# Reordered tail of the first layer norm and routing: last block's norm finish deferred, its halves swapped between engines, filler matmuls added before the last queue step

A Trainium2 kernel in Tile, reviewed for correctness before it was run.

## The reference

~~~python
import math
import jax, jax.numpy as jnp
from jax import lax
import numpy as np
D_MODEL = 1024
BATCH = 1
SEQ = 512
DEPTH = 1
A_HEADS = 8
A_LAT = 128
A_HEAD_DIM = 64
IDX_HEADS = 8
IDX_DIM = 64
TOPK_MAX = 256
B_HEADS = 8
B_KV_HEADS = 2
B_HEAD_DIM = 64
WINDOW = 128
BLOCK = 128
N_BUCKETS = 32
MAX_DISTANCE = 128
N_BIAS_HEADS = A_HEADS + B_HEADS
N_GROUPS = 4
EXPERTS_PER_GROUP = 8
N_EXPERTS = N_GROUPS * EXPERTS_PER_GROUP
EXPERT_TOPK = 2
D_EXPERT = 256
ALPHA = (2 * DEPTH) ** 0.25
BETA = (8 * DEPTH) ** -0.25
LN_EPS = 1e-5
RMS_EPS = 1e-6
IN_WIDTHS = (A_HEADS * A_LAT, A_LAT, IDX_HEADS * IDX_DIM, IDX_DIM, IDX_HEADS,
             B_HEADS * B_HEAD_DIM, B_KV_HEADS * B_HEAD_DIM, B_KV_HEADS * B_HEAD_DIM, D_MODEL, D_MODEL)
IN_WIDTH = (A_HEADS * A_LAT + A_LAT + IDX_HEADS * IDX_DIM + IDX_DIM + IDX_HEADS
            + B_HEADS * B_HEAD_DIM + 2 * B_KV_HEADS * B_HEAD_DIM + 2 * D_MODEL)
kernel_name = "hybrid_dsa_swa_sink_hmoe_deepnorm"
def _split_points():
    return [int(v) for v in np.cumsum(IN_WIDTHS)[:-1]]
def layer_norm(x, g, b):
    xf = x.astype(jnp.float32)
    mu = xf.mean(-1, keepdims=True)
    var = jnp.square(xf - mu).mean(-1, keepdims=True)
    return ((xf - mu) * lax.rsqrt(var + LN_EPS) * g.astype(jnp.float32) + b.astype(jnp.float32)).astype(x.dtype)
def rms_norm(x, g):
    xf = x.astype(jnp.float32)
    ms = jnp.square(xf).mean(-1, keepdims=True)
    return (xf * lax.rsqrt(ms + RMS_EPS) * g.astype(jnp.float32)).astype(x.dtype)
def t5_bucket(dist):
    n = jnp.maximum(dist, 0)
    max_exact = N_BUCKETS // 2
    nf = jnp.maximum(n, 1).astype(jnp.float32)
    large = max_exact + (jnp.log(nf / max_exact) / math.log(MAX_DISTANCE / max_exact)
                         * (N_BUCKETS - max_exact)).astype(jnp.int32)
    large = jnp.minimum(large, N_BUCKETS - 1)
    return jnp.where(n < max_exact, n, large).astype(jnp.int32)
def dsa_branch(q_lat, c_kv, q_idx, k_idx, w_idx, w_uv, bias_tab):
    bsz, L = c_kv.shape[:2]
    k_sel = min(TOPK_MAX, L // 4)
    n_blk = L // BLOCK
    key_pos = jnp.arange(L, dtype=jnp.int32)
    idx_scale = IDX_DIM ** -0.5
    w_scale = IDX_HEADS ** -0.5
    att_scale = A_LAT ** -0.5
    bias_a = bias_tab[:, :A_HEADS]
    gather = jax.vmap(lambda kv_b, i_b: kv_b[i_b])
    def to_blocks(a):
        return jnp.moveaxis(a.reshape((bsz, n_blk, BLOCK) + a.shape[2:]), 1, 0)
    def one_block(args):
        blk, qa, qi, wi = args
        q_pos = blk * BLOCK + jnp.arange(BLOCK, dtype=jnp.int32)
        s = jnp.einsum('bthd,bsd->bths', qi, k_idx) * idx_scale
        score = jnp.einsum('bths,bth->bts', jax.nn.relu(s), wi * w_scale).astype(jnp.float32)
        causal = key_pos[None, :] <= q_pos[:, None]
        score = jnp.where(causal[None], score, -jnp.inf)
        _, sel = lax.top_k(score, k_sel)
        kv = gather(c_kv, sel)
        dist = q_pos[None, :, None] - sel
        valid = dist >= 0
        bias = jnp.moveaxis(bias_a[t5_bucket(dist)], -1, 2).astype(jnp.float32)
        logits = jnp.einsum('bthc,btkc->bthk', qa, kv).astype(jnp.float32) * att_scale + bias
        logits = jnp.where(valid[:, :, None, :], logits, -jnp.inf)
        p = jax.nn.softmax(logits, axis=-1).astype(kv.dtype)
        o = jnp.einsum('bthk,btkc->bthc', p, kv)
        return jnp.einsum('bthc,hcd->bthd', o, w_uv)
    out = lax.map(one_block, (jnp.arange(n_blk, dtype=jnp.int32), to_blocks(q_lat),
                              to_blocks(q_idx), to_blocks(w_idx)))
    return jnp.moveaxis(out, 0, 1).reshape(bsz, L, A_HEADS * A_HEAD_DIM)
def swa_branch(q, k, v, sinks, bias_tab):
    bsz, L = q.shape[:2]
    n_blk = L // BLOCK
    grp = B_HEADS // B_KV_HEADS
    qb = q.reshape(bsz, n_blk, BLOCK, B_KV_HEADS, grp, B_HEAD_DIM)
    def band(a):
        a = jnp.pad(a, ((0, 0), (BLOCK, 0), (0, 0), (0, 0)))
        a = a.reshape(bsz, n_blk + 1, BLOCK, B_KV_HEADS, B_HEAD_DIM)
        return jnp.concatenate([a[:, :-1], a[:, 1:]], axis=2)
    kb, vb = band(k), band(v)
    t_loc = jnp.arange(BLOCK, dtype=jnp.int32)[:, None]
    s_loc = jnp.arange(2 * BLOCK, dtype=jnp.int32)[None, :]
    dist = t_loc + BLOCK - s_loc
    in_window = (dist >= 0) & (dist < WINDOW)
    blk_ids = jnp.arange(n_blk, dtype=jnp.int32)[:, None, None]
    mask = in_window[None] & ((blk_ids > 0) | (s_loc >= BLOCK)[None])
    bias = bias_tab[:, A_HEADS:][t5_bucket(dist)].astype(jnp.float32)
    bias = jnp.transpose(bias, (2, 0, 1)).reshape(B_KV_HEADS, grp, BLOCK, 2 * BLOCK)
    logits = jnp.einsum('bntkgd,bnskd->bnkgts', qb, kb).astype(jnp.float32) * (B_HEAD_DIM ** -0.5) + bias
    logits = jnp.where(mask[None, :, None, None], logits, -jnp.inf)
    sink = sinks.astype(jnp.float32).reshape(1, 1, B_KV_HEADS, grp, 1, 1)
    m = jnp.maximum(logits.max(-1, keepdims=True), sink)
    p = jnp.exp(logits - m)
    p = (p / (p.sum(-1, keepdims=True) + jnp.exp(sink - m))).astype(v.dtype)
    o = jnp.einsum('bnkgts,bnskd->bntkgd', p, vb)
    return o.reshape(bsz, L, B_HEADS * B_HEAD_DIM)
def hier_moe(x, w_group, b_group, w_router, b_router, w_gate, w_up, w_down):
    bsz, L, d = x.shape
    xt = x.reshape(-1, d)
    g_logits = (xt @ w_group).astype(jnp.float32) + b_group.astype(jnp.float32)
    g_prob = jax.nn.softmax(g_logits, axis=-1)
    g_sel = jnp.argmax(g_logits, axis=-1).astype(jnp.int32)
    g_w = jnp.take_along_axis(g_prob, g_sel[:, None], axis=-1)
    e_logits = ((xt @ w_router).astype(jnp.float32) + b_router.astype(jnp.float32))
    e_logits = e_logits.reshape(-1, N_GROUPS, EXPERTS_PER_GROUP)
    e_logits = jnp.take_along_axis(e_logits, g_sel[:, None, None], axis=1)[:, 0]
    e_prob = jax.nn.softmax(e_logits, axis=-1)
    top_p, top_i = lax.top_k(e_prob, EXPERT_TOPK)
    top_w = g_w * top_p / top_p.sum(-1, keepdims=True)
    expert_id = g_sel[:, None] * EXPERTS_PER_GROUP + top_i
    combine = (jax.nn.one_hot(expert_id, N_EXPERTS, dtype=jnp.float32) * top_w[..., None]).sum(1)
    combine = combine.astype(x.dtype)
    out = jnp.zeros_like(xt)
    for e in range(N_EXPERTS):
        h = jax.nn.silu(xt @ w_gate[e]) * (xt @ w_up[e])
        out = out + combine[:, e:e + 1] * (h @ w_down[e])
    return out.reshape(bsz, L, d)
def setup_inputs(seed: int = 0) -> dict:
    key = jax.random.key(seed)
    ks = jax.random.split(key, 20)
    f32 = jnp.float32
    def nrm(k, shape, scale):
        return jax.random.normal(k, shape, f32) * scale
    a_width = A_HEADS * A_HEAD_DIM
    b_width = B_HEADS * B_HEAD_DIM
    return {
        "x": nrm(ks[0], (BATCH, SEQ, D_MODEL), 1.0),
        "w_in": nrm(ks[1], (DEPTH, D_MODEL, IN_WIDTH), D_MODEL ** -0.5),
        "kv_norm_g": 1.0 + nrm(ks[2], (DEPTH, A_LAT), 0.02),
        "w_uv": nrm(ks[3], (DEPTH, A_HEADS, A_LAT, A_HEAD_DIM), A_LAT ** -0.5),
        "w_branch_a": nrm(ks[4], (DEPTH, a_width, D_MODEL), a_width ** -0.5),
        "sinks": nrm(ks[5], (DEPTH, B_HEADS), 0.5),
        "w_branch_b": nrm(ks[6], (DEPTH, b_width, D_MODEL), b_width ** -0.5),
        "w_out": nrm(ks[7], (DEPTH, D_MODEL, D_MODEL), BETA * D_MODEL ** -0.5),
        "rel_bias": nrm(ks[8], (N_BUCKETS, N_BIAS_HEADS), 0.5),
        "ln1_g": 1.0 + nrm(ks[9], (DEPTH, D_MODEL), 0.02),
        "ln1_b": nrm(ks[10], (DEPTH, D_MODEL), 0.02),
        "w_group": nrm(ks[11], (DEPTH, D_MODEL, N_GROUPS), D_MODEL ** -0.5),
        "b_group": nrm(ks[12], (DEPTH, N_GROUPS), 0.01),
        "w_router": nrm(ks[13], (DEPTH, D_MODEL, N_EXPERTS), D_MODEL ** -0.5),
        "b_router": nrm(ks[14], (DEPTH, N_EXPERTS), 0.01),
        "w_gate": nrm(ks[15], (DEPTH, N_EXPERTS, D_MODEL, D_EXPERT), D_MODEL ** -0.5),
        "w_up": nrm(ks[16], (DEPTH, N_EXPERTS, D_MODEL, D_EXPERT), D_MODEL ** -0.5),
        "w_down": nrm(ks[17], (DEPTH, N_EXPERTS, D_EXPERT, D_MODEL), BETA * D_EXPERT ** -0.5),
        "ln2_g": 1.0 + nrm(ks[18], (DEPTH, D_MODEL), 0.02),
        "ln2_b": nrm(ks[19], (DEPTH, D_MODEL), 0.02),
    }
def reference(x, w_in, kv_norm_g, w_uv, w_branch_a, sinks, w_branch_b, w_out, rel_bias,
              ln1_g, ln1_b, w_group, b_group, w_router, b_router, w_gate, w_up, w_down,
              ln2_g, ln2_b):
    bsz, L, _ = x.shape
    splits = _split_points()
    for layer in range(DEPTH):
        proj = x @ w_in[layer]
        (q_lat, c_kv, q_idx, k_idx, w_idx, q_b, k_b, v_b, gate_a, gate_b) = jnp.split(proj, splits, axis=-1)
        c_kv = rms_norm(c_kv, kv_norm_g[layer])
        y_a = dsa_branch(q_lat.reshape(bsz, L, A_HEADS, A_LAT), c_kv,
                         q_idx.reshape(bsz, L, IDX_HEADS, IDX_DIM), k_idx, w_idx,
                         w_uv[layer], rel_bias)
        y_b = swa_branch(q_b.reshape(bsz, L, B_HEADS, B_HEAD_DIM),
                         k_b.reshape(bsz, L, B_KV_HEADS, B_HEAD_DIM),
                         v_b.reshape(bsz, L, B_KV_HEADS, B_HEAD_DIM),
                         sinks[layer], rel_bias)
        merged = (jax.nn.sigmoid(gate_a) * (y_a @ w_branch_a[layer])
                  + jax.nn.sigmoid(gate_b) * (y_b @ w_branch_b[layer]))
        x = layer_norm(ALPHA * x + merged @ w_out[layer], ln1_g[layer], ln1_b[layer])
        ffn = hier_moe(x, w_group[layer], b_group[layer], w_router[layer], b_router[layer],
                       w_gate[layer], w_up[layer], w_down[layer])
        x = layer_norm(ALPHA * x + ffn, ln2_g[layer], ln2_b[layer])
    return x
_drawn_inputs = setup_inputs
def setup_inputs(seed=0):
    import zlib
    import numpy as np
    out = dict(_drawn_inputs(seed))
    spreads = {}
    factors = {'kv_norm_g': 8.0,
     'sinks': 161.165,
     'b_group': 18.506,
     'b_router': 23.113,
     'ln2_g': 24.559,
     'ln2_b': 24.033,
     'w_branch_b': 3.843}
    for name, (base, spread) in spreads.items():
        noise = np.random.default_rng([zlib.crc32(name.encode()), seed]).standard_normal(out[name].shape)
        drawn = base * np.exp(spread * noise) if base else spread * noise
        out[name] = __import__('jax').numpy.asarray(drawn.astype(out[name].dtype))
    for name, factor in factors.items():
        out[name] = (out[name] * factor).astype(out[name].dtype)
    return out
~~~

## The kernel before

This version passed the check below.

Parts that the change does not touch are left out, as marked.

~~~python
import functools
import math
from contextlib import ExitStack
import concourse.bass as bass
import concourse.tile as tile
from concourse import mybir
from concourse.masks import make_identity
from concourse._compat import with_exitstack
F32 = mybir.dt.float32
F32R = mybir.dt.float32r
BF16 = mybir.dt.bfloat16
I32 = mybir.dt.int32
AF = mybir.ActivationFunctionType
ALU = mybir.AluOpType
AX = mybir.AxisListType
PSUM = bass.MemoryType.PSUM
DRAM = bass.MemoryType.DRAM
P = 128
D = 1024
T = 512
NB = 4
KC = 8
NE = 32
CAP = 64
NEG = -float(2.0 ** 100)
GONE = -3.0e38
ALPHA = 2.0 ** 0.25
LN_EPS = 1e-5
RMS_EPS = 1e-6
PAGES = 22
WARM = 14
CUT2 = (768, 768, 832, 832)
DEV_E = 1
ST_SPLIT = 0
OV_AT = 8
LAST_K = 0
PIN_N = 15
PZ_PRE = 2
ACT_STATS = (0, 1, 2, 3)
SQ_PRE = 3
CEN_ON = 1
CEN = {3: 0}
KEEP = ('tensor', 'scalar', 'vector', 'gpsimd')
SP_PRE = 1
PIN_A = 1
DUMMY = 1
G2_AT = 4
BR_AT = (5, 7)
BR_AHEAD = 2
AHEAD_B = 2
PREP_AT = {6: (0,), 7: (1,)}
QU_AT = (2, 0)
FI_AT = (2, 0)
TU_AT = 3
PQ = 2
PIN_S = ()
PA_AT = 6
SILU = 1
TR_FIRST = 1
NO_AT = 6
FG_K = {}
F_A = 4
F_B = 3
F_C = 12
CUT1 = 512
KEEP1 = 15
KEEP1_E = ('tensor', 'scalar', 'vector')
HEAD = 4
LAST_N = (0, 1, 1, 2, 1, 2, 1, 0)
P_TR = 0
P_UP = 0
P_TH = 0
P_DN = 1
P_CO = 1
PRE = [3, 6]
WO_PRE = {9: 10, 15: 17}
WO_LAST = 18
HOLD = 1
ORDER = ["k", "i0", "i1", "i2", "i3", "t0", "t1", "t2", "t3", "K", "b0", "g0", "b1", "g1", "b2", "g2", "b3", "g3",
         "q0", "q1", "q2", "q3", "g4", "q4", "g5", "q5", "g6", "q6", "g7", "q7"] + [f"g{i}" for i in range(8, 16)]
TILES = [n for n in ORDER if n[0] != "t"]
SWA_AT = "g3"
FB = (0, 2, 2, 2)
FG = (3, 3, 3)
SWA_FILL = (2, 2, 2)
TK = (1, 2)
class Engine:
    def __init__(self, tc, engine):
        self.tc, self.engine, self.kept = tc, engine, False
    def __getattr__(self, name):
        f = getattr(self.engine, name)
        if not self.kept:
            return f
        def kept(*a, **k):
            i = f(*a, **k)
            self.tc.keep_in_program_order(i)
            return i
        return kept
class Engines:
    def __init__(self, tc):
        self.nc = tc.nc
        self.tensor, self.scalar, self.vector, self.gpsimd = (Engine(tc, e) for e in (tc.nc.tensor, tc.nc.scalar,
                                                                                      tc.nc.vector, tc.nc.gpsimd))
    def keep(self, on, *names):
        for n in names:
# ... lines 106 to 109 left out
def block_kernel(ctx: ExitStack, tc: tile.TileContext, xT, x, w_tm, w_in, w_uv, w_br, w_out, relb, oh,
                 kv_g, sinks, ln1_g, ln1_b, ln1_t, w_rt, b_rt, w_up, w_dn, ln2_g, ln2_b, out):
    nc = Engines(tc)
    const = ctx.enter_context(tc.tile_pool(name="const", bufs=1))
    dram = ctx.enter_context(tc.tile_pool(name="dram", bufs=1, space=DRAM))
    psum = ctx.enter_context(tc.tile_pool(name="psum", bufs=1, space=PSUM))
    front = ExitStack()
    half = {"pool": front.enter_context(tc.tile_pool(name="psumf", bufs=1, space=PSUM)), "joint": False}
    small = ctx.enter_context(tc.tile_pool(name="small", bufs=4))
    pages = ctx.enter_context(tc.tile_pool(name="pages", bufs=1))
    def bank(tag, bufs, pool=None):
        return (pool or psum).tile([P, 512], F32, name=tag, tag=tag, bufs=bufs)
    def front_bank(tag):
        return bank("qt", 4, half["pool"]) if half["joint"] else bank(tag, 2, half["pool"])
    def mm_bank():
        return bank("mm", 2)
    def qk_bank():
# ... lines 127 to 131 left out
    def page(dt, name):
        return pages.tile([P, 2048], dt, name=name, tag="pg", bufs=PAGES)
    def temp(dt, name, tag="ms"):
        return pages.tile([P, 512], dt, name=name, tag=tag, bufs={"ms": 4, "pt": 5}[tag])
    pin = tc.keep_in_program_order
    def bcast(src, n):
        return bass.AP(tensor=src.tensor, offset=src.offset, ap=[[0, P], [1, n]])
# ... lines 139 to 141 left out
    def mm3(o, a, b, start, stop):
        nc.tensor.matmul(o, a[0], b[0], start=start, stop=False)
        nc.tensor.matmul(o, a[0], b[1], start=False, stop=False)
        nc.tensor.matmul(o, a[1], b[0], start=False, stop=stop)
    raws, tiles = {}, {}
    at = {"load": 0, "split": 0}
    def w_load_upto(n):
        while at["load"] < min(n, len(TILES) // 2):
            i = at["load"]
            raws[i] = page(F32, "wraw")
            if i == 0:
                nc.sync.dma_start(raws[i][:, 0:1024], w_in[i][:, 0:1024])
            else:
                nc.sync.dma_start(raws[i], w_in[i])
            at["load"] += 1
    def w_split_upto(n):
# ... lines 158 to 167 left out
    def stream():
        for i, name in enumerate(ORDER):
            if name[0] == "t":
                ts = slice(int(name[1]) * P, (int(name[1]) + 1) * P)
                o = mm_bank()[:, 0:256]
                for k in range(KC):
                    mm3(o, (xhl[k][0][:, ts], xhl[k][1][:, ts]), (tmhv[:, k], tmlv[:, k]), k == 0, k == KC - 1)
# ... lines 175 to 182 left out
            t0 = P if name[0] == "i" else 0
            o = mm_bank()[:, :T - t0]
            for k in range(KC):
                mm3(o, (hi[:, k], lo[:, k]), (xhl[k][0][:, t0:], xhl[k][1][:, t0:]), k == 0, k == KC - 1)
# ... lines 187 to 189 left out
        for j in range(AHEAD_B):
            yield from branch_part(j, 1)
    steps = stream()
    done = set()
    def fill(n):
        for _ in range(n):
            done.add(next(steps, None))
    def need(name):
        while name not in done:
            fill(1)
    iot = const.tile([P, T], F32, name="iot")
    nc.gpsimd.iota(iot, pattern=[[1, T]], base=1, channel_multiplier=0, allow_small_or_imprecise_dtypes=True)
    part1 = const.tile([P, 1], F32, name="part1")
    nc.gpsimd.iota(part1, pattern=[[0, 1]], base=1, channel_multiplier=1, allow_small_or_imprecise_dtypes=True)
    before = const.tile([P, P], BF16, name="before")
    nc.vector.tensor_scalar(before, iot[:, 0:P], part1, None, op0=ALU.is_gt)
    ones = const.tile([P, P], BF16, name="ones")
    nc.vector.memset(ones, 1.0)
    rank4 = const.tile([P, 4], F32, name="rank4")
    nc.vector.tensor_scalar(rank4, iot[:, 0:4], -1.0, 5.0, op0=ALU.mult, op1=ALU.add)
    info = const.tile([P, NB, 16, 5], BF16, name="info")
    nc.vector.tensor_copy(info[:, :, :, 0:1], part1[:, None, None, :].to_broadcast([P, NB, 16, 1]))
    for b in range(NB):
        nc.vector.memset(info[:, b, :, 1:2], float(b))
    ident = const.tile([P, P], F32, name="ident")
    make_identity(nc, ident)
    identr = const.tile([P, P], F32R, name="identr")
    nc.vector.tensor_copy(identr, ident)
    tri = const.tile([P, P], F32, name="tri")
    nc.gpsimd.memset(tri, 0.0)
    nc.gpsimd.affine_select(out=tri, in_=tri, pattern=[[-1, P]], compare_op=ALU.is_ge, fill=NEG, base=0,
                            channel_multiplier=1)
    warm = temp(BF16, "warm")
    nc.vector.memset(warm, 0.0)
    relx = small.tile([33, 16], F32, name="relx", bufs=1)
    nc.vector.memset(relx[32:33], NEG)
    ohp = page(F32, "ohp")
    rows = ohp[:, 1024:2048]
    dra = dram.tile([8, 640], F32, name="dra")
    drb = dram.tile([8, 384], F32, name="drb")
    ska = dram.tile([8, P, 256], F32, name="ska")
    skb = dram.tile([8, P, 512], F32, name="skb")
    w_load_upto(1)
    xr = [page(F32, "xraw") for _ in range(2)]
    for q in range(2):
        for s in range(2):
            c = slice(s * 1024, (s + 1) * 1024)
            nc.sync.dma_start(xr[q][:, c], xT[q][:, c])
    nc.sync.dma_start(raws[0][:, 1024:2048], w_in[0][:, 1024:2048])
    w_load_upto(2)
    wup = bank("mm", 2)
    for i in range(WARM):
        nc.tensor.matmul(wup, warm[:, 0:P], warm, start=True, stop=True)
    w_split_upto(1)
    for q in range(2):
        xh = page(F32R, "xh")
        xl = page(F32R, "xl")
        for s in range(2):
            c = slice(s * 1024, (s + 1) * 1024)
            split(xr[q][:, c], xh[:, c], xl[:, c])
        for k in range(4):
            xhl.append((xh[:, k * T:(k + 1) * T], xl[:, k * T:(k + 1) * T]))
    kvg = const.tile([P, P], F32, name="kvg")
    nc.sync.dma_start(kvg, bcast(kv_g, P))
    snk = const.tile([P, 8], F32, name="snk")
    nc.sync.dma_start(snk, bcast(sinks, 8))
    tmraw = page(F32, "tmraw")
    nc.sync.dma_start(tmraw, w_tm)
    nc.sync.dma_start(relx[0:32], relb)
    nc.sync.dma_start(ohp[0:33, 0:1024], oh)
    pgV = page(F32, "pgV")
    ckv = pgV[:, 0:512].rearrange("p (b c) -> p b c", b=NB)
    vb = pgV[:, 512:1024].rearrange("p (b c) -> p b c", b=NB)
    widx = const.tile([P, NB, 8], F32, name="widx")
    def stack_heads(src_ps, n, scale, h, dst):
        for s in range(2):
# ... lines 266 to 268 left out
            nc.vector.scalar_tensor_tensor(t[64:128], src, scale, t[0:64].bitcast(F32), op0=ALU.mult,
                                           op1=ALU.subtract)
    def stack_keys(src, t, s):
        a, b = (slice(z * 64, (z + 1) * 64) for z in (s, 1 - s))
        nc.scalar.activation(t[a, 0], src, AF.Copy)
        nc.vector.tensor_sub(t[a, 1], src, t[a, 0].bitcast(F32))
        nc.sync.dma_start(t[b].bitcast(F32), t[a].bitcast(F32))
    pgA = page(F32R, "pgA")
    pgB = page(F32R, "pgB")
# ... lines 278 to 289 left out
    ms4 = small.tile([P, NB], F32, name="ms4", bufs=1)
# ... lines 291 to 298 left out
    post["k"] = post_k
    post["i"] = lambda i, ps: stack_heads(ps, 384, 1.0, i, qs)
    post["t"] = post_t
    def bias_rows():
        for a, n, h in ((640, 384, 8), (0, 512, 0), (512, 128, 0)):
            pr = qk_bank()
            nc.tensor.matmul(pr[0:8, 0:n], relx[:, h:h + 8], ohp[0:33, a:a + n], start=True, stop=True)
            nc.vector.tensor_copy(rows[0:8, a:a + n], pr[0:8, 0:n])
        for dr, a, cols, n, sk in ((drb, 640, 384, 256, ska), (dra, 0, 640, 512, skb)):
            nc.gpsimd.dma_start(dr, rows[0:8, a:a + cols])
            nc.gpsimd.dma_start(sk, bass.AP(tensor=dr.tensor, offset=dr.offset + P - 1,
                                            ap=[[cols, 8], [-1, P], [1, n]]))
    need("i0")
# ... lines 312 to 317 left out
    def index_score(b, h):
# ... lines 319 to 322 left out
        lh = qs[h // 4][:, c:c + P]
        nc.tensor.matmul(ps[:, :n], lh, kidx[:, 0, :n], start=True, stop=False)
        nc.tensor.matmul(ps[:, :n], lh, kidx[:, 1, :n], start=False, stop=True)
        rl = temp(F32, "rl")
        nc.scalar.activation(rl[:, :n], ps[:, :n], AF.Relu, scale=0.125)
# ... lines 328 to 343 left out
    def topk_steps():
        for b in range(1, NB):
            acc = score[b]
            for r in range(16):
                mx = small.tile([P, 8], F32, name="mx8")
                pin(nc.vector.max(out=mx, in_=acc))
                yield 1
                pin(nc.vector.match_replace(out=acc, in_to_replace=mx, in_values=acc, imm_value=GONE))
                yield 1
            pin(nc.vector.tensor_scalar(msk[b], acc, -2.0e38, NEG, op0=ALU.is_gt, op1=ALU.mult))
            yield 1
    tk = topk_steps()
# ... lines 356 to 404 left out
    def swa_logits(b):
        n = P if b == 0 else 2 * P
        per = 512 // n
        m8 = small.tile([P, 8], F32, name="m8")
        Ls = []
        pgL = page(F32, "Lb")
        for c in range(8 // per):
            psq = qk_bank()
            L = pgL[:, c * 512:(c + 1) * 512]
# ... lines 414 to 428 left out
    def swa_probs(b, Ls, m8):
        s8 = small.tile([P, 8], F32, name="s8a")
        nm = small.tile([P, 8], F32, name="nm")
        nc.vector.tensor_scalar(nm, m8, -1.0, None, op0=ALU.mult)
        se = small.tile([P, 8], F32, name="se")
# ... lines 434 to 491 left out
    def dsa_logits(h):
# ... lines 493 to 495 left out
        m4 = small.tile([P, 4], F32, name="ma4")
# ... lines 497 to 511 left out
        s4 = small.tile([P, 4], F32, name="sa4")
        nm = small.tile([P, 4], F32, name="nma")
# ... lines 514 to 555 left out
    def dsa_up(i):
        pu = pv_bank()
        for s in range(2):
            nc.tensor.matmul(pu[s * 64:(s + 1) * 64], wuv[:, 2 * i + s], oTs[2 * i + s], start=True, stop=True)
        nc.scalar.activation(yah[:, i], pu, AF.Copy)
        nc.vector.tensor_sub(yal[:, i], pu, yah[:, i].bitcast(F32))
    braws, bhls, merged = {}, {}, []
    def br_load(i):
        braws[i] = page(F32, "braw")
        nc.sync.dma_start(braws[i], w_br[i])
    def br_prep(j):
        if j < 8:
            if j // 2 not in braws:
                br_load(j // 2)
            bhl = page(F32R, "bhl")
# ... lines 571 to 574 left out
    def branch_part(j, r):
        if j not in bhls:
            br_prep(j)
        bv = bhls[j]
        pb = mm_bank() if r else qk_bank()
        for k in range(4):
            mm3(pb, (bv[:, 0, r, k], bv[:, 1, r, k]), (ys[r][0][:, k], ys[r][1][:, k]), k == 0, k == 3)
# ... lines 582 to 605 left out
    def wo_load(i):
        woraw[i] = page(F32, "woraw")
        nc.sync.dma_start(woraw[i], w_out[i])
    def wo_prep(i):
        hi, lo = page(F32R, "woh"), page(F32R, "wol")
        raw = woraw.pop(i)
        for z in range(2):
            c = slice(z * 1024, (z + 1) * 1024)
            split(raw[:, c], hi[:, c], lo[:, c])
        for k in range(KC):
# ... lines 616 to 620 left out
    loaded = {"n": 0}
    def load_pieces(n, start=nc.sync.dma_start):
        for e, q in pieces[loaded["n"]:n]:
            t = page(F32, "wexp")
# ... lines 625 to 627 left out
            else:
                start(t, w_dn[e])
                dns[e] = t
        loaded["n"] = max(n, loaded["n"])
    sel = const.tile([P, NB, NE], BF16, name="sel")
    wts = const.tile([P, NB, NE], F32, name="wts")
    key = const.tile([P, NB, NE], F32, name="key")
    lgt = const.tile([P, NB, 36], F32, name="lgt")
    lgm = const.tile([P, NB, NE], F32, name="lgm")
    tops = const.tile([P, 2, NB], F32, name="tops")
    wrt = const.tile([P, KC, 36], F32, name="wrt")
    nc.sync.dma_start(wrt, w_rt.rearrange("p (k c) -> p k c", k=KC))
    ln1c = const.tile([P, 2, KC], F32, name="ln1c")
    nc.sync.dma_start(ln1c, ln1_t.rearrange("p (z k) -> p z k", z=2))
    cst = const.tile([P, 2, 36], F32, name="cst")
    def route_consts():
        brt = temp(F32, "brt")[:, 0:36]
        nc.sync.dma_start(brt, bcast(b_rt, 36))
        bw = temp(F32, "bw")[:, 0:KC * 36].rearrange("p (k c) -> p k c", k=KC)
        nc.vector.tensor_tensor(bw, wrt, ln1c[:, 1, :, None].to_broadcast([P, KC, 36]), ALU.mult)
# ... lines 648 to 653 left out
        pc = qk_bank()
        nc.tensor.matmul(pc[:, 0:72], one, sums, start=True, stop=True)
        nc.vector.tensor_copy(cst[:, 0], pc[:, 0:36])
        nc.vector.tensor_add(cst[:, 1], pc[:, 36:72], brt)
    def branch(j):
        for i in range(j, min(j + BR_AHEAD, 7) + 1):
            if i not in bhls:
                br_prep(i)
        for r in (1, 0):
            if (j, r) not in us:
                for _ in branch_part(j, r):
                    pass
        bhls.pop(j)
        u = [us.pop((j, r)) for r in range(2)]
        nc.gpsimd.tensor_add(u[0], u[0], u[1])
        if j == 0:
            merged.extend(page(F32R, "merged") for _ in range(NB))
        for b in range(NB):
            src = u[0][:, b * P:(b + 1) * P]
            hi, lo = (merged[b][:, z * D + j * P:z * D + (j + 1) * P] for z in range(2))
            nc.scalar.activation(hi, src, AF.Copy, scale=0.5)
            nc.vector.scalar_tensor_tensor(lo, src, 0.5, hi.bitcast(F32), op0=ALU.mult, op1=ALU.subtract)
    for j in range(8):
        branch(j)
        if j == 1:
            route_consts()
            wo_load(0)
        if j == 3:
            wo_prep(0)
            wo_load(1)
        if j == 5:
            wo_prep(1)
            load_pieces(PRE[0])
    accs = [page(F32, "acc") for _ in range(2)]
    acc = [accs[b // 2][:, (b % 2) * D:(b % 2 + 1) * D] for b in range(NB)]
    for q in range(2):
        nc.sync.dma_start(accs[q].rearrange("p (b d) -> p b d", b=2),
                          x.rearrange("(b p) d -> p b d", p=P)[:, 2 * q:2 * q + 2])
    wo_load(2)
    g1 = page(F32, "ln1")
    nc.sync.dma_start(g1[:, 0:D], bcast(ln1_g, D))
    nc.sync.dma_start(g1[:, D:2 * D], bcast(ln1_b, D))
    load_pieces(PRE[1])
    def stats(z, st, q):
        nc.vector.bn_stats(st[:, q], z[:, q * T:(q + 1) * T])
    def scaled(z, a, s, w, op0, op1, cut):
        c = slice(0, cut)
        nc.vector.scalar_tensor_tensor(z[:, c], a[:, c], s, w[:, c], op0=op0, op1=op1)
    def others(z, a, rs, sh, g, cut):
        if cut == D:
            return
        c = slice(cut, D)
        nc.scalar.activation(z[:, c], a[:, c], AF.Identity, scale=rs, bias=sh)
        nc.gpsimd.tensor_mul(z[:, c], z[:, c], g[:, 0:D][:, c])
        nc.gpsimd.tensor_add(z[:, c], z[:, c], g[:, D:2 * D][:, c])
    eps = const.tile([P, 2], F32, name="eps")
    one = const.tile([P, 1], F32, name="one1")
    nc.vector.memset(eps[:, 0:1], LN_EPS)
    nc.vector.memset(eps[:, 1:2], LN_EPS / ALPHA ** 2)
    plg = qk_bank()[:, 0:NB * 36].rearrange("p (b c) -> p b c", b=NB)
    xts = {}
    def router_turn(b, q):
        tp = tr_bank()
        for k in range(2):
            c = (q * 2 + k) * P
            nc.tensor.transpose(tp[:, k * P:(k + 1) * P], acc[b][:, c:c + P], ident)
        xt = temp(F32, "x1T")
        nc.scalar.activation(xt[:, 0:256], tp[:, 0:256], AF.Copy)
        xts[b, q] = xt
    def router_part(b, q):
        xt = xts.pop((b, q))
        for k in range(2):
            nc.tensor.matmul(plg[:, b], xt[:, k * P:(k + 1) * P], wrt[:, q * 2 + k],
                             start=(b == 0 and q == 0 and k == 0), stop=(q == 3 and k == 1), skip_group_check=True)
    def normed(b):
        mv = small.tile([P, 2], F32, name="mv")
        rs = small.tile([P, 1], F32, name="rs")
        r = small.tile([P, 4], F32, name="rr", bufs=2)
        mx = small.tile([P, 16], F32, name="mx16", bufs=2)
        z = acc[b]
        nc.vector.bn_aggr(mv, sts[b])
        nc.scalar.activation(rs, mv[:, 1:2], AF.Sqrt, bias=eps[:, 0:1])
        nc.vector.tensor_scalar(r[:, 0:1], mv[:, 0:1], -1.0, None, op0=ALU.mult)
        scaled(z, z, mv[:, 0:1], g1[:, 0:D], ALU.subtract, ALU.mult, CUT1)
        nc.vector.memset(mx[:, 8:16], -GONE)
        nc.vector.reciprocal(rs, rs)
        nc.vector.tensor_mul(r[:, 2:3], r[:, 0:1], rs)
        others(z, z, rs, r[:, 2:3], g1, CUT1)
        lg = lgt[:, b]
        nc.vector.scalar_tensor_tensor(lg, cst[:, 0], r[:, 0:1], plg[:, b], op0=ALU.mult, op1=ALU.add)
        nc.vector.scalar_tensor_tensor(lg, lg, rs, cst[:, 1], op0=ALU.mult, op1=ALU.add)
        gm = tops[:, 0, b:b + 1]
        nc.vector.tensor_reduce(gm, lg[:, 0:4], axis=AX.X, op=ALU.max)
        gv = small.tile([P, 4], F32, name="gv", bufs=2)
        nc.vector.scalar_tensor_tensor(gv, lg[:, 0:4], gm, rank4, op0=ALU.is_equal, op1=ALU.mult)
        nc.vector.tensor_reduce(r[:, 1:2], gv, axis=AX.X, op=ALU.max)
        nc.vector.tensor_scalar(gv, gv, r[:, 1:2], NEG, op0=ALU.is_lt, op1=ALU.mult)
        nc.vector.tensor_tensor(lgm[:, b].rearrange("p (g e) -> p g e", g=4),
                                lg[:, 4:36].rearrange("p (g e) -> p g e", g=4),
                                gv[:, :, None].to_broadcast([P, 4, 8]), ALU.add)
        nc.vector.max(out=mx[:, 0:8], in_=lgm[:, b])
        nc.vector.tensor_copy(mx[:, 8:10], mx[:, 0:2])
        s32 = small.tile([P, NE], F32, name="s32", bufs=2)
        nc.vector.match_replace(out=s32, in_to_replace=mx[:, 8:16], in_values=lgm[:, b], imm_value=GONE)
        nc.vector.tensor_scalar(sel[:, b], s32, -2.0e38, None, op0=ALU.is_lt)
        scaled(z, z, rs, g1[:, D:2 * D], ALU.mult, ALU.add, CUT1)
        nc.gpsimd.dma_start(x1d[b * P:(b + 1) * P], z)
        nc.vector.tensor_copy(tops[:, 1, b:b + 1], mx[:, 0:1])
    def queue(b):
        pp = qk_bank()
        for bb in range(b):
            nc.tensor.matmul(pp[:, 0:NE], ones, sel[:, bb], start=(bb == 0), stop=False)
        nc.tensor.matmul(pp[:, 0:NE], before, sel[:, b], start=(b == 0), stop=True)
        nc.vector.scalar_tensor_tensor(key[:, b], pp[:, 0:NE], 1.0, sel[:, b], op0=ALU.add, op1=ALU.mult)
    def route_weights():
        eg = small.tile([P, NB, 4], F32, name="eg", bufs=1)
        nc.vector.tensor_tensor(eg, lgt[:, :, 0:4], tops[:, 0, :, None].to_broadcast([P, NB, 4]), ALU.subtract)
        nc.scalar.activation(eg, eg, AF.Exp)
        nc.vector.tensor_tensor(wts, lgm, tops[:, 1, :, None].to_broadcast([P, NB, NE]), ALU.subtract)
        nc.scalar.activation(wts, wts, AF.Exp)
        if SILU:
            nc.scalar.activation(one, wts[:, 0, 0:1], AF.Silu)
        r = small.tile([P, 2, NB], F32, name="wr", bufs=1)
        nc.vector.tensor_reduce(r[:, 0], eg, axis=AX.X, op=ALU.add)
        nc.vector.tensor_mul(wts, wts, sel)
        nc.vector.tensor_reduce(r[:, 1], wts, axis=AX.X, op=ALU.add)
        nc.vector.scalar_tensor_tensor(r[:, 0], r[:, 0], ALPHA, r[:, 1], op0=ALU.mult, op1=ALU.mult)
        nc.vector.reciprocal(r[:, 0], r[:, 0])
        nc.vector.tensor_tensor(wts, wts, r[:, 0, :, None].to_broadcast([P, NB, NE]), ALU.mult)
        wp = small.tile([P, NB, 16], F32, name="wp", bufs=1)
        nc.vector.tensor_add(wp, wts[:, :, 0:16], wts[:, :, 16:32])
        for c in range(3):
            nc.vector.tensor_copy(info[:, :, :, 2 + c], wp)
            if c < 2:
                nc.vector.tensor_sub(wp, wp, info[:, :, :, 2 + c])
    tok = const.tile([P, 16], F32, name="tok")
    wsl = const.tile([P, 16], F32, name="wsl")
    idx = const.tile([P, 16], I32, name="idx")
    def slots(i0, i1, weighted=True):
        pi = qk_bank()
        v = small.tile([P, 2, 8], F32, name="sl", bufs=2)
        c = slice(i0, i1)
        Gs = []
        def collect(a, n):
            for i, G in enumerate(Gs):
                for b in range(NB):
                    nc.tensor.matmul(pi[:, i * 8 + a:i * 8 + n], G[:, b], info[:, b, i0 + i, a:n], start=(b == 0),
                                     stop=(b == NB - 1))
            nc.vector.tensor_copy(v[:, :, a:n], pi[:, 0:16].rearrange("p (i c) -> p i c", c=8)[:, :, a:n])
# ... lines 803 to 805 left out
        for i in range(i0, i1):
            G = temp(BF16, "G")[:, 0:T].rearrange("p (b s) -> p b s", b=NB)
# ... lines 808 to 818 left out
        else:
            return lambda: (collect(2, 5), weights())
    x1d = dram.tile([T, D], F32, name="x1d")
    first = [pv_bank(), pv_bank()]
    def places_of(i, b, G=None):
        G = temp(F32, "G1")[:, 0:P] if G is None else G
# ... lines 825 to 828 left out
    def first_gather(b):
        G = places_of(0, b)
        def part(k):
            nc.tensor.matmul(first[k // 4][:, (k % 4) * P:(k % 4 + 1) * P], acc[b][:, k * P:(k + 1) * P], G,
                             start=(b == 0 and k % 4 == 0), stop=(b == NB - 1 and k % 4 == 3), skip_group_check=True)
        return [functools.partial(part, k) for k in range(KC)]
    def run(parts, n):
        for _ in range(n):
            if parts:
                parts.pop(0)()
    sts = [small.tile([P, 2, 6], F32, name="st") for _ in range(NB)]
    units = [(q, b) for q in range(2) for b in range(NB)] + [(q, b) for b in range(NB) for q in (2, 3)]
    due = {}
    def later(n, k, f, *args):
        due.setdefault((n, k), []).append((f, args))
    fg = []
    for n, (q, b) in enumerate(units):
        if n == KEEP1:
            nc.keep(True, *KEEP1_E)
        if n in (4, 6):
            wo_prep(n // 2)
        cs = slice(q * 256, (q + 1) * 256)
        ps = mm_bank()[:, 0:256]
        later(n + 1, TU_AT if q == 3 else 7, router_turn, b, q)
        later(n + (1 if q == 3 else PQ), PA_AT, router_part, b, q)
        if q == 3:
            later(n + 1, NO_AT, normed, b)
            later(n + 1 + QU_AT[0], QU_AT[1], queue, b)
            later(n + 1 + FI_AT[0], FI_AT[1], lambda b: fg.extend(first_gather(b)), b)
        for k in range(KC):
            ks = slice(k * P, (k + 1) * P)
            mm3(ps, (merged[b][:, ks], merged[b][:, D:][:, ks]), wo[q, k], k == 0, k == KC - 1)
            for f, args in due.pop((n, k), ()):
                f(*args)
            if k in FG_K.get(n, ()):
                run(fg, 1)
        nc.vector.scalar_tensor_tensor(acc[b][:, cs], acc[b][:, cs], ALPHA, ps, op0=ALU.mult, op1=ALU.add)
        if q % 2:
            stats(acc[b], sts[b], q // 2)
        if n == 1:
            wo_load(3)
        if n in WO_PRE:
            load_pieces(WO_PRE[n])
    b = NB - 1
    rest_of = [f for key in sorted(due) for f in due[key] if f[1][0] < b or f[1] == (b, 2)]
    run(fg, F_A)
    router_turn(b, 3)
    for f, args in rest_of:
        f(*args)
    run(fg, F_B)
    router_part(b, 3)
    normed(b)
    if HOLD == 1:
        load_pieces(WO_LAST, lambda *a: pin(nc.gpsimd.dma_start(*a)))
    elif HOLD == 2:
        load_pieces(WO_LAST, nc.scalar.dma_start)
    else:
        load_pieces(WO_LAST)
    run(fg, F_C)
    queue(b)
    run(fg, KC * NB)
    run(first_gather(b), KC)
    nc.keep(False, *KEEP1_E)
    front.close()
    half["pool"], half["joint"] = ctx.enter_context(tc.tile_pool(name="psumb", bufs=1, space=PSUM)), True
    gathers = []
    class Pinned:
        def __init__(self, n):
            self.n = n
        def __getattr__(self, f):
            return lambda *a, **k: (pin if self.n else (lambda i: i))(getattr(nc.tensor, f)(*a, **k))
    tensor = Pinned(0)
    def gather(ix, m=P):
        pg = xgs[len(gathers) % 3]
        nc.gpsimd.memset(pg, 0.0)
        gathers.append(nc.gpsimd.indirect_dma_start(out=pg[0:m], out_offset=None, in_=x1d[:, :],
                                                    in_offset=bass.IndirectOffsetOnAxis(ap=ix, axis=0),
                                                    bounds_check=T - 1, oob_is_err=False))
        return pg
    def evac_x(banks, o):
        r = []
        for q in range(2):
            c = o[:, q * T:(q + 1) * T]
            nc.scalar.activation(c, banks[q], AF.Copy)
            r += [c[:, k * P:(k + 1) * P] for k in range(4)]
        return r
    def transposed(pg, pinned=P_TR):
# ... lines 916 to 922 left out
        return evac_x(banks, xgs[3])
    def up_proj(xt, up, ph=None, parts=(), counts=LAST_N, w_=None):
        ph = ph or mm_bank()
        for k in range(KC):
            for s in range(2):
# ... lines 928 to 931 left out
                else:
                    Pinned(P_UP).matmul(ph[s * 64:(s + 1) * 64, 0:256], xt[k][:, 0:64],
                                     up[0][k // 4][:, c + s * 256:c + (s + 1) * 256],
                                     start=(k == 0), stop=(k == KC - 1))
            run(parts, counts[k])
        h = temp(F32, "h")
        if len(up) == 2:
# ... lines 939 to 948 left out
    def turn_hidden(h, n):
        m = n * CAP
        tp = mm_bank()
        for f in range(2):
            Pinned(P_TH).transpose(tp[:, f * m:(f + 1) * m], h[:, f * P:(f + 1) * P], ident[P - m:, P - m:])
# ... lines 954 to 956 left out
    def down_half(hT, dn, hf, py=None):
        own = py is None
        py = pv_bank() if own else py
        for f in range(2):
            for s in range(2):
                c = f * P + s * 64
                Pinned(P_DN).matmul(py[s * 64:(s + 1) * 64], hT[:, c:c + 64],
                                 dn[s][:, f * D + hf * T:f * D + (hf + 1) * T], start=own and f == 0,
                                 stop=own and f == 1, skip_group_check=not own)
        return py
    def down_proj(hT, dn, w_):
        r = []
        if len(dn) == 2:
            for hf in range(2):
                py = down_half(hT, dn, hf)
                yh_, yl_ = temp(F32R, "yh", "pt"), temp(F32R, "yl", "pt")
                nc.scalar.activation(yh_, py, AF.Copy, scale=w_)
                nc.vector.scalar_tensor_tensor(yl_, py, w_, yh_.bitcast(F32), op0=ALU.mult, op1=ALU.subtract)
                r.append((yh_, yl_))
            return r
# ... lines 977 to 981 left out
        for s in range(2):
            yy = temp(F32R, "yy", "pt")
            a, b = (slice(z * 64, (z + 1) * 64) for z in (s, 1 - s))
            nc.scalar.activation(yy[a], py[a], AF.Copy, scale=w_[a])
            nc.vector.scalar_tensor_tensor(yy[b], py[a], w_[a], yy[a].bitcast(F32), op0=ALU.mult, op1=ALU.subtract)
            r.append((yy,))
        return r
# ... lines 989 to 992 left out
    def combine(ct, y, then=None):
        def part(b, hf):
# ... lines 995 to 1000 left out
            else:
                nc.vector.tensor_tensor_reduce(a, a, pc, 1.0, 0.0, ALU.add, ALU.add, sums[:, b, hf:hf + 1])
                then(b, hf)
        return [functools.partial(part, b, hf) for b in range(NB) for hf in range(2)]
    cnt = const.tile([P, NE], F32, name="cnt")
    ovt = const.tile([P, NE], F32, name="ovt")
    ovi = const.tile([P, NE], F32, name="ovi")
    ovk = const.tile([P, 4, NB], F32, name="ovk")
    novi = const.tile([P, 1], I32, name="novi")
    jc = const.tile([P, 1], F32, name="jc")
    tv = const.tile([P, NB, 2], F32, name="tv")
# ... lines 1012 to 1015 left out
    sq = const.tile([P, 1], F32, name="sq")
    nc.vector.memset(sq, 1.0)
    def overflow_tiles():
        pn = mm_bank()
        for b in range(NB):
            nc.tensor.matmul(pn[:, 0:NE], ones, sel[:, b], start=(b == 0), stop=(b == NB - 1))
        nc.vector.tensor_copy(cnt, pn[:, 0:NE])
        nc.vector.tensor_scalar(ovt, cnt, float(CAP), None, op0=ALU.is_gt)
        for m in range(2, T // CAP):
# ... lines 1025 to 1027 left out
        o = small.tile([P, NE], F32, name="ov", bufs=1)
# ... lines 1029 to 1031 left out
        nc.vector.tensor_scalar(o, o, float(CAP), -float(CAP), op0=ALU.mult, op1=ALU.add)
        g, w2 = (temp(F32, "ovg")[:, 0:NB * NE].rearrange("p (b e) -> p b e", b=NB) for _ in range(2))
        nc.vector.tensor_tensor(g, key, o[:, None, :].to_broadcast([P, NB, NE]), ALU.add)
        nc.vector.scalar_tensor_tensor(g, key, float(CAP), g, op0=ALU.is_gt, op1=ALU.mult)
        nc.vector.tensor_reduce(ovk[:, 0], g, axis=AX.X, op=ALU.max)
        nc.vector.tensor_reduce(ovk[:, 1], g, axis=AX.X, op=ALU.add)
        nc.vector.tensor_sub(ovk[:, 1], ovk[:, 1], ovk[:, 0])
        for z in range(2):
            nc.vector.tensor_tensor(w2, g, ovk[:, z, :, None].to_broadcast([P, NB, NE]), ALU.is_equal)
            nc.vector.tensor_mul(w2, w2, wts)
            nc.vector.tensor_reduce(ovk[:, 2 + z], w2, axis=AX.X, op=ALU.add)
    def overflow_tile(j):
        o = small.tile([P, NE], F32, name="ov", bufs=1)
        nc.vector.tensor_scalar(o, ovi, j, None, op0=ALU.is_le)
        ef = small.tile([P, 1], F32, name="ef", bufs=1)
        nc.vector.tensor_reduce(ef, o, axis=AX.X, op=ALU.add)
        ei = small.tile([P, 1], I32, name="ei", bufs=1)
        nc.vector.tensor_scalar(ei, ef, float(NE - 1), None, op0=ALU.min)
        er = nc.values_load(ei[0:1, 0:1], engines=[mybir.EngineType.SP], min_val=0, max_val=NE - 1)
        jt = small.tile([P, 1], F32, name="jt", bufs=1)
        if isinstance(j, float):
# ... lines 1053 to 1055 left out
        kk = small.tile([P, 2, NB], F32, name="ovkk", bufs=1)
        nc.vector.tensor_scalar(kk, ovk[:, 0:2], jt, None, op0=ALU.subtract)
        og, ow = (temp(F32, "og").rearrange("p (b z c) -> p b z c", z=2, b=NB) for _ in range(2))
        nc.vector.tensor_tensor(og.rearrange("p b z c -> p z b c"), iot[:, None, None, 0:CAP].to_broadcast([P, 2, NB, CAP]),
# ... lines 1060 to 1062 left out
        so = small.tile([P, 3], F32, name="ovs", bufs=1)
# ... lines 1064 to 1071 left out
        io = small.tile([P, 1], I32, name="ovi_", bufs=1)
# ... lines 1073 to 1108 left out
    sums = small.tile([P, NB, 2], F32, name="sums", bufs=1)
    mv4 = small.tile([P, 4, NB + 1], F32, name="mv4", bufs=1)
# ... lines 1111 to 1135 left out
    parts_of = {}
    def cut(b, hf):
        if b not in parts_of:
            parts_of[b] = page(F32R, "ahl")
# ... lines 1140 to 1149 left out
    def rest(pz, fresh=False):
# ... lines 1151 to 1165 left out
        st = small.tile([P, 2, 6], F32, name="st")
# ... lines 1167 to 1170 left out
        mv = small.tile([P, 2], F32, name="mv")
# ... lines 1172 to 1292 left out
_INS = ["xT", "x", "w_tm", "w_in", "w_uv", "w_br", "w_out", "relb", "oh", "kv_g", "sinks", "ln1_g", "ln1_b", "ln1_t",
        "w_rt", "b_rt", "w_up", "w_dn", "ln2_g", "ln2_b"]
def kernel(**inputs):
# ... lines 1296 to 1302 left out
    for name in _INS:
        a = laid[name]
        arrays[f"in_{name}_dram"] = a
        args.append(nc.dram_tensor(f"in_{name}_dram", a.shape, mybir.dt.from_np(a.dtype), kind="ExternalInput").ap())
    args.append(nc.dram_tensor("out_0_dram", (T, D), F32, kind="ExternalOutput").ap())
# ... lines 1308 to 1312 left out
~~~

## The change

The change shortens the critical path from the last output-projection unit to the first expert gather. Routing arithmetic in `normed` moves ahead of the wide scale operations, and several small vector operations become `scalar_tensor_tensor` forms using the new constants `ones32` and `neg4`. For the last token block, the final scale, store and maximum copy are deferred behind `queue(b)`, and the vector and scalar/gpsimd halves of the row are exchanged. `BUSY` matmuls into a scratch bank keep TensorE active while it waits for the selection, and the last weight piece is loaded on the sync queue.

~~~diff
--- before.py
+++ after.py
@@ -60,9 +60,9 @@
 NO_AT = 6
 FG_K = {}
 F_A = 4
 F_B = 3
-F_C = 12
+BUSY = 4
 CUT1 = 512
 KEEP1 = 15
 KEEP1_E = ('tensor', 'scalar', 'vector')
 HEAD = 4
@@ -74,9 +74,8 @@
 P_CO = 1
 PRE = [3, 6]
 WO_PRE = {9: 10, 15: 17}
 WO_LAST = 18
-HOLD = 1
 ORDER = ["k", "i0", "i1", "i2", "i3", "t0", "t1", "t2", "t3", "K", "b0", "g0", "b1", "g1", "b2", "g2", "b3", "g3",
          "q0", "q1", "q2", "q3", "g4", "q4", "g5", "q5", "g6", "q6", "g7", "q7"] + [f"g{i}" for i in range(8, 16)]
 TILES = [n for n in ORDER if n[0] != "t"]
 SWA_AT = "g3"
@@ -210,8 +209,12 @@
     info = const.tile([P, NB, 16, 5], BF16, name="info")
     nc.vector.tensor_copy(info[:, :, :, 0:1], part1[:, None, None, :].to_broadcast([P, NB, 16, 1]))
     for b in range(NB):
         nc.vector.memset(info[:, b, :, 1:2], float(b))
+    ones32 = const.tile([P, NE], F32, name="ones32")
+    nc.vector.memset(ones32, 1.0)
+    neg4 = const.tile([P, 4], F32, name="neg4")
+    nc.vector.memset(neg4, NEG)
     ident = const.tile([P, P], F32, name="ident")
     make_identity(nc, ident)
     identr = const.tile([P, P], F32R, name="identr")
     nc.vector.tensor_copy(identr, ident)
@@ -695,15 +698,15 @@
     nc.sync.dma_start(g1[:, D:2 * D], bcast(ln1_b, D))
     load_pieces(PRE[1])
     def stats(z, st, q):
         nc.vector.bn_stats(st[:, q], z[:, q * T:(q + 1) * T])
-    def scaled(z, a, s, w, op0, op1, cut):
-        c = slice(0, cut)
+    def scaled(z, a, s, w, op0, op1, cut, rev=False):
+        c = slice(cut, D) if rev else slice(0, cut)
         nc.vector.scalar_tensor_tensor(z[:, c], a[:, c], s, w[:, c], op0=op0, op1=op1)
-    def others(z, a, rs, sh, g, cut):
+    def others(z, a, rs, sh, g, cut, rev=False):
         if cut == D:
             return
-        c = slice(cut, D)
+        c = slice(0, cut) if rev else slice(cut, D)
         nc.scalar.activation(z[:, c], a[:, c], AF.Identity, scale=rs, bias=sh)
         nc.gpsimd.tensor_mul(z[:, c], z[:, c], g[:, 0:D][:, c])
         nc.gpsimd.tensor_add(z[:, c], z[:, c], g[:, D:2 * D][:, c])
     eps = const.tile([P, 2], F32, name="eps")
@@ -725,39 +728,45 @@
         for k in range(2):
             nc.tensor.matmul(plg[:, b], xt[:, k * P:(k + 1) * P], wrt[:, q * 2 + k],
                              start=(b == 0 and q == 0 and k == 0), stop=(q == 3 and k == 1), skip_group_check=True)
     def normed(b):
+        last = b == NB - 1
         mv = small.tile([P, 2], F32, name="mv")
         rs = small.tile([P, 1], F32, name="rs")
         r = small.tile([P, 4], F32, name="rr", bufs=2)
         mx = small.tile([P, 16], F32, name="mx16", bufs=2)
         z = acc[b]
+        nc.vector.memset(mx[:, 8:16], -GONE)
         nc.vector.bn_aggr(mv, sts[b])
         nc.scalar.activation(rs, mv[:, 1:2], AF.Sqrt, bias=eps[:, 0:1])
         nc.vector.tensor_scalar(r[:, 0:1], mv[:, 0:1], -1.0, None, op0=ALU.mult)
-        scaled(z, z, mv[:, 0:1], g1[:, 0:D], ALU.subtract, ALU.mult, CUT1)
-        nc.vector.memset(mx[:, 8:16], -GONE)
-        nc.vector.reciprocal(rs, rs)
-        nc.vector.tensor_mul(r[:, 2:3], r[:, 0:1], rs)
-        others(z, z, rs, r[:, 2:3], g1, CUT1)
         lg = lgt[:, b]
         nc.vector.scalar_tensor_tensor(lg, cst[:, 0], r[:, 0:1], plg[:, b], op0=ALU.mult, op1=ALU.add)
+        nc.vector.reciprocal(rs, rs)
         nc.vector.scalar_tensor_tensor(lg, lg, rs, cst[:, 1], op0=ALU.mult, op1=ALU.add)
+        nc.vector.tensor_mul(r[:, 2:3], r[:, 0:1], rs)
+        others(z, z, rs, r[:, 2:3], g1, CUT1, last)
         gm = tops[:, 0, b:b + 1]
         nc.vector.tensor_reduce(gm, lg[:, 0:4], axis=AX.X, op=ALU.max)
         gv = small.tile([P, 4], F32, name="gv", bufs=2)
         nc.vector.scalar_tensor_tensor(gv, lg[:, 0:4], gm, rank4, op0=ALU.is_equal, op1=ALU.mult)
         nc.vector.tensor_reduce(r[:, 1:2], gv, axis=AX.X, op=ALU.max)
-        nc.vector.tensor_scalar(gv, gv, r[:, 1:2], NEG, op0=ALU.is_lt, op1=ALU.mult)
+        nc.vector.scalar_tensor_tensor(gv, gv, r[:, 1:2], neg4, op0=ALU.is_lt, op1=ALU.mult)
         nc.vector.tensor_tensor(lgm[:, b].rearrange("p (g e) -> p g e", g=4),
                                 lg[:, 4:36].rearrange("p (g e) -> p g e", g=4),
                                 gv[:, :, None].to_broadcast([P, 4, 8]), ALU.add)
         nc.vector.max(out=mx[:, 0:8], in_=lgm[:, b])
-        nc.vector.tensor_copy(mx[:, 8:10], mx[:, 0:2])
+        nc.vector.scalar_tensor_tensor(mx[:, 8:10], mx[:, 0:2], 1.0, mx[:, 0:2], op0=ALU.mult, op1=ALU.max)
         s32 = small.tile([P, NE], F32, name="s32", bufs=2)
         nc.vector.match_replace(out=s32, in_to_replace=mx[:, 8:16], in_values=lgm[:, b], imm_value=GONE)
-        nc.vector.tensor_scalar(sel[:, b], s32, -2.0e38, None, op0=ALU.is_lt)
-        scaled(z, z, rs, g1[:, D:2 * D], ALU.mult, ALU.add, CUT1)
+        nc.vector.scalar_tensor_tensor(sel[:, b], s32, -2.0e38, ones32, op0=ALU.is_lt, op1=ALU.mult)
+        scaled(z, z, mv[:, 0:1], g1[:, 0:D], ALU.subtract, ALU.mult, CUT1, last)
+        if not last:
+            end_normed(b, z, rs, mx)
+        else:
+            return functools.partial(end_normed, b, z, rs, mx)
+    def end_normed(b, z, rs, mx):
+        scaled(z, z, rs, g1[:, D:2 * D], ALU.mult, ALU.add, CUT1, b == NB - 1)
         nc.gpsimd.dma_start(x1d[b * P:(b + 1) * P], z)
         nc.vector.tensor_copy(tops[:, 1, b:b + 1], mx[:, 0:1])
     def queue(b):
         pp = qk_bank()
@@ -876,19 +885,18 @@
     for f, args in rest_of:
         f(*args)
     run(fg, F_B)
     router_part(b, 3)
-    normed(b)
-    if HOLD == 1:
-        load_pieces(WO_LAST, lambda *a: pin(nc.gpsimd.dma_start(*a)))
-    elif HOLD == 2:
-        load_pieces(WO_LAST, nc.scalar.dma_start)
-    else:
-        load_pieces(WO_LAST)
-    run(fg, F_C)
+    rest_of_norm = normed(b)
+    load_pieces(WO_LAST, lambda *a: pin(nc.sync.dma_start(*a)))
+    run(fg, KC * NB)
+    wup = mm_bank()
+    for _ in range(BUSY):
+        nc.tensor.matmul(wup[:, 0:320], ones, info.rearrange("p b i c -> p (b i c)"), start=True, stop=True)
     queue(b)
-    run(fg, KC * NB)
-    run(first_gather(b), KC)
+    parts = first_gather(b)
+    rest_of_norm()
+    run(parts, KC)
     nc.keep(False, *KEEP1_E)
     front.close()
     half["pool"], half["joint"] = ctx.enter_context(tc.tile_pool(name="psumb", bufs=1, space=PSUM)), True
     gathers = []
~~~

## The check

The check is the build for the chip, then a run in the instruction-level simulator with its race detector on. The run must end, and the outputs must be finite and agree with the reference within bounds. The ways it can end:

A. it passes
B. a data race: two accesses to the same memory (SBUF, PSUM or DRAM) that nothing orders, a PSUM bank conflict among them
C. a semaphore race: a wait that different increments can meet, or an increment or clear that is not ordered with a wait and can change what the wait sees
D. deadlock or hang: instructions wait on each other for ever, whether the build finds the cycle, the simulator stops, or the run times out
E. NaN or inf turns up in an output or on the way
F. wrong values: finite, but they differ from the reference by more than the check allows
G. a read of memory that was never written or still holds another tile's data, or an access out of bounds
H. the build refuses the kernel: no space, an operand or instruction that the hardware rules do not allow, or a check of the builder such as low-precision accumulation
I. the chip stops the program with an error

## The review, before the run

**Filler matmuls (least trusted).** The new code is `nc.tensor.matmul(wup[:, 0:320], ones, info.rearrange("p b i c -> p (b i c)"), start=True, stop=True)`. `info` is `[P, NB, 16, 5]`, so the moving operand covers all 4·16·5 = 320 columns.

The writers of `info` visible before this point are the `tensor_copy` into `info[:, :, :, 0:1]` and the `memset` of `info[:, b, :, 1:2]`. They fill 2 of every 5 columns, 128 in total.

Columns 2 to 4 (192 of 320) are written only by `nc.vector.tensor_copy(info[:, :, :, 2 + c], wp)` in `route_weights`. That function needs `lgt` and `tops[:, 1]` for all four blocks. The last `tops[:, 1, b:b + 1]` is now written in `end_normed`, through `rest_of_norm()`, which stands after the filler. No call to `route_weights` appears before it.

Dependency tracking therefore makes the later writes wait for the filler's read; it cannot give the filler data. The existing `collect(a, n)` reads only `info[..., a:n]`, with a separate later `collect(2, 5)`, which fits weights that arrive late. The start-up filler avoids this fault because `warm` is set by `nc.vector.memset(warm, 0.0)`.

`info` is in the `const` pool with one buffer, so these bytes are its own but were never written. The simulator holds NaN there. `wup` is never read, and a later matmul with `start=True` replaces it, so the final output would not carry the NaN. The fault shows at the filler's read, or as NaN in its product.

**Swapped halves.** `CUT1` is 512 and D is 1024. With `rev`, `scaled` takes 512..1023 and `others` takes 0..511. Both `scaled` calls for the last block pass true, and `others` receives `last`, so every column is covered once. Safe.

**Deferred finish.** `z`, `rs` and `mx` stay live in the `functools.partial`. No further `rs` or `mx16` tile is made before it runs. `parts = first_gather(b)` creates only the placement tile G beforehand. The matmuls on `acc[b]` run in `run(parts, KC)`, after `rest_of_norm()`. The `x1d` store also follows the final scale. Safe.

**Gather accumulation.** `rest_of` adds block 2's gather parts to `fg`. `run(fg, KC * NB)` drains blocks 0 to 2 before block 3, so the start and stop flags in the two `first` banks keep their order. Safe.

**Routing arithmetic.** `reciprocal(rs, rs)` still precedes the second `lg` operation and `r[:, 2:3]`. `(gv < r1) * neg4` equals the former multiply by NEG. `max(x*1, x)` is a copy. `(s32 < -2e38) * ones32` gives exact 0 or 1 in `sel`. Shapes match: 4 for `neg4`, 32 for `ones32`. Safe.

**Pages.** After unit 15 the live pages come to about 2 for `accs`, 1 for `g1` and 18 pieces, which is 21 of 22. The last `wexp` therefore does not need the page of `g1`, which `rest_of_norm` still reads. The sync load feeds nothing in the norm. No cycle was found.

**Cross-engine order.** PE `queue(3)`, then vector `key` and the placement tile, then the final vector scale, then the PE gather: a chain without a cycle under the kept program order.

**PSUM.** `wup` takes one of two `mm` slots, 320 fp32 columns fit one 2 KiB bank, and the four writes are in order on one engine. Safe.

**Space.** `ones32` and `neg4` add 144 bytes per partition before padding. Pages and temporaries already take about 194 KiB of the roughly 208 KiB usable that the Trainium skill's "SBUF — State Buffer" page gives. The remaining constants are not counted here, so a small doubt stays.

**What could let it pass.** The only route is a simulator that does not examine matmul operands or products that nobody reads. The routing code uses finite sentinels (`NEG`, `GONE`) rather than infinities, which suggests intermediates are examined. Between G and E, the unwritten read is the first event and the cause.

Chances: A 14%, B 2%, C 1%, D 5%, E 28%, F 3%, G 42%, H 5%, I 0%.

Forecast: G

## The result

The version read memory that it had not written, or went out of bounds.

~~~text
RuntimeError: Attempt to read data for sbuf tensor info_82 (id: 11) accessed memory that's partially uninitialized
~~~

## The repair

A later version passed the same check. Against the failing version:

~~~diff
--- before.py
+++ after.py
@@ -885,19 +885,19 @@
     for f, args in rest_of:
         f(*args)
     run(fg, F_B)
     router_part(b, 3)
     rest_of_norm = normed(b)
     load_pieces(WO_LAST, lambda *a: pin(nc.sync.dma_start(*a)))
     run(fg, KC * NB)
     wup = mm_bank()
     for _ in range(BUSY):
-        nc.tensor.matmul(wup[:, 0:320], ones, info.rearrange("p b i c -> p (b i c)"), start=True, stop=True)
+        nc.tensor.matmul(wup, ones, iot.bitcast(BF16)[:, 0:T], start=True, stop=True)
     queue(b)
     parts = first_gather(b)
     rest_of_norm()
     run(parts, KC)
     nc.keep(False, *KEEP1_E)
     front.close()
     half["pool"], half["joint"] = ctx.enter_context(tc.tile_pool(name="psumb", bufs=1, space=PSUM)), True
     gathers = []
     class Pinned:
~~~

## Why

The fault is the filler added just before `queue(b)`: `nc.tensor.matmul(wup[:, 0:320], ones, info.rearrange("p b i c -> p (b i c)"), start=True, stop=True)`. Its moving operand is the whole of `info`, a tile of shape `[P, NB, 16, 5]`, which is 4·16·5 = 320 columns.

At that point only two fields of each group of five have been written. Field 0 comes from `nc.vector.tensor_copy(info[:, :, :, 0:1], ...)`, and field 1 from `nc.vector.memset(info[:, b, :, 1:2], float(b))` for the four values of `b`. That is 128 columns.

The other 192 columns, fields 2 to 4, are written by `nc.vector.tensor_copy(info[:, :, :, 2 + c], wp)` in `route_weights`. That function reads `tops[:, 1]` for all blocks. For the last block this column is written in `end_normed`, which runs through `rest_of_norm()`, and that call stands after the filler. So `route_weights` cannot usefully have run earlier.

Tracking dependencies does not help. It can make the later write wait for the earlier read, but it cannot move a write in front of a read that the code issues first. The matmul therefore reads a tile of which 128 of 320 columns hold data, and the simulator stops with "accessed memory that's partially uninitialized". The word "partially" fits this count, and `info_82` carries this tile's name.

The repair changes one statement: `nc.tensor.matmul(wup, ones, iot.bitcast(BF16)[:, 0:T], start=True, stop=True)`. `iot` is `[P, T]` in fp32 and is filled whole at the start by `nc.gpsimd.iota(iot, ...)`. Seen as bf16 it has 1024 columns, and the first 512 are the bytes of the values 1 to 256.

Integers up to 256 fit the eight significant bits of bf16, so each high half is the value itself and each low half is zero. The operand is written and finite, and bf16 matches `ones`.

This cures the read, since the matmul no longer touches unwritten bytes. It does not hide the read behind a clear of `info`. The output going from 320 columns to the full bank changes how long the filler runs, not its correctness, and 512 fp32 columns still fit one bank.

The other lines of the repair diff are context. The repaired version keeps the deferred norm finish, the swapped halves, the `ones32` and `neg4` forms and the load on the sync queue. It passed, so none of these breaks the check there.

The message names the tensor and not the instruction. The other readers of `info` in the lines shown are `collect` and the `tensor_sub` in `route_weights`, which reads a field just after the copy that writes it. The tie to the filler rests on the column count, and on a passing repair that changes that statement alone. The message does not say which of the `BUSY` = 4 identical matmuls stopped; the first already reads every column.

## On a chip

Probably only the checker objects: on a chip the 192 columns would hold leftover bytes, and their product would go to a scratch bank that no line shown reads. The Trainium skill's "PSUM — Partial Sum Buffer" page says that a matmul with `first_mm` overwrites its output, so junk would not add into a next group in that bank whose first matmul sets that flag. This rests on that page and on the code; no run on a chip is shown.

## The review in hindsight

The forecast was right. The deciding step was to count the operand's columns against its writers: "They fill 2 of every 5 columns, 128 in total", with the rest "written only by" the copy in `route_weights`. It then showed that the missing writer depends on `rest_of_norm()`, which comes after the filler.

The review also separated ordering from initialisation, saying that tracking makes later writes wait but "cannot give the filler data". The comparison with `warm`, which is cleared before its own filler matmuls, pointed the same way.

It left 28% on E because the unwritten bytes read as NaN. The simulator refused the read itself, as the review's closing argument for G had it. The repaired version keeps the places it closed as safe, apart from the filler's width, and it passed.

## What to carry to other kernels

A matmul whose result nobody reads still reads its operands. When filler work borrows a tile that happens to be at hand, count which of its columns have been written by that point in the code.

A tile filled field by field is a poor choice if any field comes from a later stage. A constant written whole at the start, such as the `iot` of the repair, does not have this fault.
